# A change to a kernel

A Trainium2 kernel in Tile. Each change is traced through the code before it is run; then its result is given, and at the end why.

## The inputs

From the reference program:

~~~python
D_MODEL = 1024
BATCH = 1
SEQ = 512
DEPTH = 1
GRID_W = 64
CTX_LEN = 256
HEAD_DIM = 128
N_Q_HEADS = 4
N_KV_HEADS = 2
Q_PER_KV = N_Q_HEADS // N_KV_HEADS
ATTN_WIDTH = N_Q_HEADS * HEAD_DIM
KV_WIDTH = N_KV_HEADS * HEAD_DIM
AXIS_DIM = HEAD_DIM // 2
ROPE_THETA = 10000.0
Q_BLOCK = 128
CONV_WIDTH = D_MODEL - ATTN_WIDTH
CONV_K = 3
MIX_WIDTH = ATTN_WIDTH + CONV_WIDTH
Q_END = ATTN_WIDTH
K_END = Q_END + KV_WIDTH
KV_END = K_END + KV_WIDTH
CB_END = KV_END + CONV_WIDTH
CC_END = CB_END + CONV_WIDTH
IN_COLS = CC_END + CONV_WIDTH
N_EXPERTS = 32
TOP_K = 4
D_FF = D_MODEL
SWIGLU_LIMIT = 7.0
SWIGLU_ALPHA = 1.702
MOE_BLOCK = 128
N_MOD = 6
NORM_EPS = 1e-6
kernel_name = "hybrid_conv_gqa_moe_prefix_dit_block"
_first_inputs = setup_inputs
_narrow_inputs = setup_inputs
~~~

The reference program's inputs, by name, type and shape:

~~~text
x: float32 [1, 512, 1024]
c: float32 [1, 1024]
ctx: float32 [1, 256, 1024]
c_ctx: float32 [1024]
w_ada: float32 [1, 1024, 6144]
b_ada: float32 [1, 6144]
g_norm1: float32 [1, 1024]
g_norm2: float32 [1, 1024]
w_in: float32 [1, 1024, 2560]
g_q: float32 [1, 128]
g_k: float32 [1, 128]
w_conv: float32 [1, 3, 512]
w_out: float32 [1, 1024, 1024]
w_router: float32 [1, 1024, 32]
b_router: float32 [1, 32]
w_gate_up: float32 [1, 32, 1024, 2048]
b_gate_up: float32 [1, 32, 2048]
w_down: float32 [1, 32, 1024, 1024]
b_down: float32 [1, 32, 1024]
g_final: float32 [1024]
~~~

## The kernel

This version passes the check below. Parts that the changes do not touch are left out, as marked.

~~~python
from contextlib import ExitStack
import numpy as np
import concourse.bass as bass
import concourse.tile as tile
from concourse import mybir
from concourse._compat import with_exitstack
import concourse._compat as _compat
def _warn_once_fixed(msg, *args, **kwargs):
    kwargs.pop("level", None)
_compat.warn_once_per_call_stack = _warn_once_fixed
_compat.log.warn_once_per_call_stack = _warn_once_fixed
try:
    bass.log.warn_once_per_call_stack = _warn_once_fixed
except Exception:
    pass
F32 = mybir.dt.float32
F32R = mybir.dt.float32r
BF16 = mybir.dt.bfloat16
I32 = mybir.dt.int32
U32 = mybir.dt.uint32
AF = mybir.ActivationFunctionType
OP = mybir.AluOpType
AX = mybir.AxisListType
PSUM = bass.MemoryType.PSUM
DRAM = bass.MemoryType.DRAM
ENG = mybir.EngineType
P = 128
D = 1024
KC = D // P
SEQ = 512
NT = SEQ // P
CTX = 256
NC_T = CTX // P
HD = 128
NQ = 4
NKV = 2
NK = (SEQ + CTX) // P
E = 32
TOPK = 4
NOV = 16
LIN = 8.0
EPS = 1e-6
LIMIT = 7.0
ALPHA = 1.702
SCALE = HD ** -0.5
RING = 3
RING2 = 4
RING3 = 1
ROWS_AT = 13
ON_POOL = (6, 8, 10, 12)
BIAS_AT = (26, 40, 43)
HL = 6
PLAN = ("a0 a1 ctx a2 a3 a4 a5 a6 a7 kv0 xa kv1 xb small q0 r0 r1 q1 r2 r3 cc0 cc1 r4 r5 cx0 r6 r7 r8 cx1 r9 r10 r11 cb0 "
        "r12 r13 r14 cb1 r15 w01 w00 w11 w10")
SPREAD = {10: 5, 11: 6}
SPREAD_END = {3: 0, 4: 1, 8: 2, 9: 3, 10: 4, 11: 7}
SAFE = "the value is built on chip from counts and stays in the range"
def raw_ap(t, offset, dims):
    return bass.AP(tensor=t.tensor, offset=t.offset + offset, ap=dims)
@with_exitstack
def dit_block(ctx, tc, x, c, cx, c_ctx, w_ada, b_ada, g_norm1, g_norm2, w_in, g_q, g_k, w_conv, w_out,
# ... lines 62 to 64 left out
    V, S, G, T, DQ = nc.vector, nc.scalar, nc.gpsimd, nc.tensor, nc.sync
    cst = ctx.enter_context(tc.tile_pool(name="cst", bufs=1))
    ringp = ctx.enter_context(tc.tile_pool(name="ring", bufs=RING))
    hlp = ctx.enter_context(tc.tile_pool(name="hl", bufs=HL))
    xp = ctx.enter_context(tc.tile_pool(name="xp", bufs=1))
    psA = ctx.enter_context(tc.tile_pool(name="psA", bufs=1, space=PSUM))
    psT = ctx.enter_context(tc.tile_pool(name="psT", bufs=1, space=PSUM))
    dram = ctx.enter_context(tc.tile_pool(name="dram", bufs=1, space=DRAM))
    ctx.enter_context(tc.manual_schedule())
    def pair(tag):
        return psA.tile([P, 2, 512], F32, name=tag)
    def bank(tag=None):
        state["bank"] += 1
        return psT.tile([P, 512], F32, name=tag or "TV"[state["bank"] % 2])
    def flat(ap):
        return ap.rearrange("p a b -> p (a b)")
    plan, chunks = [], {}
    state = {"next": 0, "ring": [ringp] * RING, "slot": 0, "bank": 0, "summed": False, "late": 0}
    def add(key, ap, shape):
        plan.append((key, ap, shape))
    def fetch():
        i = state["next"]
        if i >= len(plan):
            return
        key, ap, shape = plan[i]
        if key[0] == "sum" and not state["summed"]:
            state["late"] += 1
            return
        state["next"] += 1
        if callable(ap):
            ap()
            fetch()
            return
        pool = state["ring"][state["slot"] % len(state["ring"])]
        state["slot"] += 1
        t = pool.tile([P, 2048], F32, name="raw")
        if key[0] == "sum":
            ap = ACC[ap * P:(ap + 1) * P, :]
        if key[0] == "rows":
            ap = H2[ap * 2 * P:(ap + 1) * 2 * P, :].rearrange("(t p) d -> p t d", p=P)
        DQ.dma_start(t[:, 0:shape[0]] if len(shape) == 1 else t.rearrange("p (a b) -> p a b", a=shape[0]), ap)
        chunks[key] = t
    def split(key, into=None, eng=V):
        t = chunks.pop(key)
        res = []
        for h in range(2):
            src = t[:, h * 1024:(h + 1) * 1024]
            if into is None:
                hi = hlp.tile([P, 1024], F32R, name="hi")
                lo = hlp.tile([P, 1024], F32R, name="lo")
            else:
                hi, lo = into[:, 2 * h, :], into[:, 2 * h + 1, :]
            S.activation(hi, src, AF.Copy)
            eng.tensor_sub(lo, src, hi)
            res.append((hi, lo))
        fetch()
        return res
    def mm3(o, lh, ll, rh, rl, start, stop):
        T.matmul(o, lh, rh, start=start, stop=False)
        T.matmul(o, lh, rl, start=False, stop=False)
        T.matmul(o, ll, rh, start=False, stop=stop)
    ident = cst.tile([P, P], F32)
    iota = cst.tile([P, P], F32)
    rank = cst.tile([P, NT, E], F32)
    tokp1 = cst.tile([P, NT], F32)
    p513 = cst.tile([P, 1], F32)
    ones_bf = cst.tile([P, P], BF16)
    ones_r = cst.tile([P, P], F32R)
    ones_f = ones_r.bitcast(F32)
    spread = cst.tile([E, 2 * E + 2], F32)
    Ej = cst.tile([P, NT * TOPK, E], F32)
    rk = cst.tile([P, NT * TOPK], F32)
    gates = cst.tile([P, NT * TOPK], F32)
    Mk = cst.tile([P, NT, E], BF16)
    mcol = cst.tile([P, 16], F32)
    front, early = ExitStack(), ExitStack()
    ep = early.enter_context(tc.tile_pool(name="ep", bufs=1, side="right"))
    fp = front.enter_context(tc.tile_pool(name="fp", bufs=1))
    t4 = front.enter_context(tc.tile_pool(name="t4", bufs=3))
    crows = fp.tile([16, P], F32, name="crows", tag="oh")
    DQ.dma_start(crows[0:8, :], c.rearrange("b (k n) -> (b k) n", n=P))
    S.dma_start(crows[8:16, :], c_ctx.rearrange("(k n) -> k n", n=P))
    rows = fp.tile([64, P], F32, name="rows")
# ... lines 148 to 153 left out
    rg = ep.tile([P, 768], F32, name="rg")
    rope_t = rg[:, 0:512].rearrange("p (t c a f) -> p t c a f", t=NT, c=2, a=2)
    gqk = rg[:, 512:768].rearrange("p (a d) -> p a d", a=2)
    wr = fp.tile([P, KC, E], F32)
    br = fp.tile([P, E], F32)
    def load_ctx():
        t = fp.tile([P, NC_T, D], F32, name="ctx_t", tag="s8a")
        xs["ctx"] = t
        for i in range(NC_T):
            DQ.dma_start(t[:, i, :], cx[0, i * P:(i + 1) * P, :])
    def load_x(i0):
        if i0 == 0:
            xs["x"] = fp.tile([P, NT, D], F32, name="x_t", tag="s16x")
        for i in range(i0, i0 + 2):
            DQ.dma_start(xs["x"][:, i, :], x[0, i * P:(i + 1) * P, :])
    def load_small():
        DQ.dma_start(rg[:, 0:512], rope.rearrange("p t c a f -> p (t c a f)"))
        DQ.dma_start(gqk[:, 0, :], raw_ap(g_q, 0, [[0, P], [1, P]]))
        DQ.dma_start(gqk[:, 1, :], raw_ap(g_k, 0, [[0, P], [1, P]]))
        DQ.dma_start(wr, raw_ap(w_router, 0, [[E, P], [P * E, KC], [1, E]]))
        DQ.dma_start(br, raw_ap(b_router, 0, [[0, P], [1, E]]))
    def add_in(name, col, h):
        add((name, h), raw_ap(w_in, h * 4 * P * inp + col, [[inp, P], [P * inp, 4], [1, 512]]), [4, 512])
    def add_rest(*ids):
        for i in ids:
            hf, k = divmod(i, KC)
            add(("rest", i), raw_ap(w_ada, k * P * ada_w + 2048 + hf * 2048, [[ada_w, P], [1, 2048]]), [2048])
    def add_wo(n, h):
        add(("wo", n, h), raw_ap(w_out, h * 4 * P * D + n * 512, [[D, P], [P * D, 4], [1, 512]]), [4, 512])
    cols_of = {"kv": 512, "q": 0, "cc": 1536, "cx": 2048, "cb": 1024}
    for item in PLAN.split():
# ... lines 185 to 192 left out
        elif item[0] == "w":
            add_wo(int(item[1]), int(item[2]))
        else:
            add_in(item[:-1], cols_of[item[:-1]], int(item[-1]))
    def add_rows(e, s):
        i = e * 12 + s - ROWS_AT
        if i in (0, 1):
            add(("rows", i), i, [2, D])
# ... lines 201 to 215 left out
    warm = fp.tile([P, 1], F32)
    V.memset(warm, 0.0)
    S.activation(warm, warm, AF.Sigmoid)
    jp = t4.tile([P, P], I32, name="jp", tag="t4")
    G.iota(jp, pattern=[[1, P]], base=0, channel_multiplier=-1)
    V.tensor_scalar(ident, jp, 0.0, None, op0=OP.is_equal)
    tp = bank()
    T.transpose(tp[:, 0:16], crows, ident[0:16, 0:16])
    upper = fp.tile([P, P], BF16)
    V.tensor_scalar(upper, jp, 0.0, None, op0=OP.is_gt)
    V.memset(spread, 1.0)
    V.tensor_scalar(spread[:, 0:E], jp[0:E, 0:E], 0.0, None, op0=OP.is_gt)
    V.tensor_scalar(spread[:, E:2 * E], jp[0:E, 0:E], 0.0, None, op0=OP.is_equal)
    G.iota(iota, pattern=[[1, P]], base=0, channel_multiplier=0, allow_small_or_imprecise_dtypes=True)
    G.iota(tokp1, pattern=[[P, NT]], base=1, channel_multiplier=1, allow_small_or_imprecise_dtypes=True)
    G.iota(p513, pattern=[[0, 1]], base=SEQ + 1, channel_multiplier=1, allow_small_or_imprecise_dtypes=True)
    G.memset(ones_bf, 1.0)
    V.tensor_scalar(ones_r, jp, 0.0, 1.0, op0=OP.mult, op1=OP.add)
    def rnorm(name, ssq, n, width):
        hx = fp.tile([P, n], F32, name=name + "_h")
        y = fp.tile([P, n], F32, name=name + "_r")
        t = fp.tile([P, n], F32, name=name + "_t")
        newton(y, hx, t, ssq, n, width)
        return y
    def newton(*args):
        for _ in newton_steps(*args):
            pass
    def newton_steps(y, hx, t, ssq, n, width):
        V.tensor_scalar(hx, ssq, -0.5 / width, -0.5 * EPS, op0=OP.mult, op1=OP.add)
        yield
        V.tensor_scalar(t.bitcast(I32), hx.bitcast(I32), 1, None, op0=OP.logical_shift_right)
# ... lines 247 to 249 left out
        for _ in range(3):
            if n == 1:
                V.scalar_tensor_tensor(t, y, hx, y, op0=OP.mult, op1=OP.mult)
            else:
                V.tensor_mul(t, y, y)
                yield
# ... lines 256 to 259 left out
    ccol = fp.tile([P, 16], F32)
    V.tensor_copy(ccol, tp[:, 0:16])
    sg = fp.tile([P, 16], F32)
    S.activation(sg, ccol, AF.Sigmoid)
    sl = fp.tile([P, 2, KC], F32)
    V.tensor_mul(flat(sl), ccol, sg)
    c4 = fp.tile([P, KC, 4], F32R, name="c4", tag="e0")
    c4f = fp.tile([P, KC, 4], F32, name="c4f", tag="e1")
    slp = sl.rearrange("p a k -> p k a")
    V.tensor_copy(c4[:, :, 0:2], slp)
    V.tensor_sub(c4[:, :, 2:4], slp, c4[:, :, 0:2])
    G.memset(c4f, 0.0)
    G.tensor_copy(c4f[:, :, 0:2], slp)
    ssq = {"c": fp.tile([P, NC_T], F32, name="ssq_c"), "x": fp.tile([P, NT], F32, name="ssq_x")}
    def square(key, src, i, eng=S):
        j = t4.tile([P, D], F32, name="t4")
        v, total = src[:, i, :], ssq[key][:, i:i + 1]
        if eng is S:
            S.activation(j, v, AF.Square, accum_out=total)
        else:
            V.scalar_tensor_tensor(j, v, 1.0, v, op0=OP.mult, op1=OP.mult, accum_out=total)
    ad = [pair("S"), pair("J")]
    for k in range(KC):
        raw = chunks.pop(("ada", k))
        def whole(h):
            for n in range(2):
                T.matmul(ad[h][0:4, n, :], c4f[:, k, :], raw[:, h * 1024 + n * 512:h * 1024 + n * 512 + 512],
                         start=k == 0, stop=k == KC - 1)
        if k == 3:
            whole(0)
        else:
            hi = hlp.tile([P, 1024], F32R, name="hi")
            lo = hlp.tile([P, 1024], F32R, name="lo")
            S.activation(hi, raw[:, 0:1024], AF.Copy)
            V.tensor_sub(lo, raw[:, 0:1024], hi)
        whole(1)
        if k != 3:
            for w, last in ((hi, False), (lo, True)):
                for n in range(2):
                    T.matmul(ad[0][0:4, n, :], c4[:, k, :], w[:, n * 512:(n + 1) * 512],
                             start=(k == 0 and not last), stop=(k == KC - 1 and last))
        fetch()
        if k == 3:
            square("c", xs["ctx"], 0)
            square("c", xs["ctx"], 1)
            rc = rnorm("nc", ssq["c"], NC_T, D)
            for i in range(NC_T):
                V.tensor_scalar(xs["ctx"][:, i, :], xs["ctx"][:, i, :], rc[:, i:i + 1], None, op0=OP.mult)
            tp = bank()
            T.transpose(tp[:, 0:44], rows[0:44, :], ident[0:44, 0:44])
            cols = fp.tile([P, 44], F32)
            V.tensor_copy(cols, tp[:, 0:44])
    ctxt = xs["ctx"]
    mod4 = ep.tile([4, 2 * D], F32, name="mod4", tag="s8d")
    mod4b = t4.tile([4, 512], F32, name="t4")
    S.activation(mod4[:, D:2 * D], flat(ad[1][0:4]), AF.Copy)
    V.tensor_copy(mod4[:, 0:512], ad[0][0:4, 0, :])
    S.activation(mod4b, ad[0][0:4, 1, :], AF.Copy)
    kv_w = split(("kv", 0), eng=G)
    tp = bank()
    for i in range(16):
        src = mod4b[:, (i - 4) * P:(i - 3) * P] if 4 <= i < 8 else mod4[0:4, i * P:(i + 1) * P]
        T.transpose(tp[:, 4 * i:4 * i + 4], src, ident[0:4, 0:4])
    m4 = fp.tile([P, 16, 4], F32)
    V.tensor_copy(flat(m4), tp[:, 0:64])
    mod = fp.tile([P, 2, 16], F32)
    V.tensor_add(mod.rearrange("p a k -> p k a"), m4[:, :, 0:2], m4[:, :, 2:4])
    V.tensor_add(mod, mod, cols[:, None, 8:24].to_broadcast([P, 2, 16]))
    V.scalar_tensor_tensor(mod[:, :, 8:16], mod[:, :, 8:16], 1.0, cols[:, None, 0:8].to_broadcast([P, 2, 8]),
                           op0=OP.add, op1=OP.mult)
    hT = [(fp, ep)[i].tile([P, KC, SEQ], F32R, name=f"hT{i}", tag=f"s16h{i}") for i in range(2)]
    hcT = [ep.tile([P, KC, CTX], F32R, name=f"hcT{i}", tag=("s8b", "s8d")[i]) for i in range(2)]
    vrow = ep.tile([P, NK, 256], F32, name="vrow")
    def turn_rows(p_, src, n, k0):
        for kk in range(512 // (n * P)):
            for i in range(n):
                T.transpose(p_[:, (kk * n + i) * P:(kk * n + i + 1) * P], src[:, i, (k0 + kk) * P:(k0 + kk + 1) * P],
                            ident)
    def modulate(p_, n, cond, dst, k0):
        w = n * P
        per = 512 // w
        h32 = t4.tile([P, 512], F32, name="t4")
        for kk in range(per):
            k = k0 + kk
            S.activation(h32[:, kk * w:(kk + 1) * w], p_[:, kk * w:(kk + 1) * w], AF.Identity,
                         scale=mod[:, cond, 8 + k:9 + k], bias=mod[:, cond, k:k + 1])
        hv, lv = flat(dst[0][:, k0:k0 + per, :]), flat(dst[1][:, k0:k0 + per, :])
        V.tensor_copy(hv, h32)
        V.tensor_sub(lv, h32, hv)
    def proj_rows(tag, hs, toks, w, between=None):
        a = pair(tag)
        for k in range(KC):
            hi, lo = w[k // 2]
            sl_ = slice((k % 2) * 512, (k % 2) * 512 + 512)
            for n, t in enumerate(toks):
                ts_ = slice(t * P, (t + 1) * P)
                mm3(a[:, n, :], hs[0][:, k, ts_], hs[1][:, k, ts_], hi[:, sl_], lo[:, sl_], k == 0, k == KC - 1)
            if between:
                between(k)
        return a
    tabs = {}
    def make_tabs(g):
        t_ = fp.tile([P, 2, NT, P], F32, name="tabs", tag=f"mix{1 - g}")
        for cs in range(2):
            for t in range(NT):
                G.tensor_tensor(t_[:, cs, t, :].rearrange("p (h d f) -> p h d f", h=2, d=2),
                                gqk[:, g, :].rearrange("p (h d f) -> p h d f", h=2, d=2),
                                rope_t[:, t, cs, :, None, :].to_broadcast([P, 2, 2, 32]), op=OP.mult)
        tabs[g] = t_
    ssk = fp.tile([P, NK * NKV], F32)
    ssqh = fp.tile([P, NT * NQ], F32)
    def head_ss(dst, a, lo_, nh):
        sq = t4.tile([P, 2, nh, HD], F32, name="t4")
        S.activation(sq.rearrange("p a h d -> p a (h d)"), a[:, :, lo_:lo_ + nh * HD], AF.Square)
        V.tensor_reduce(dst, sq.rearrange("p a h d -> p (a h) d"), axis=AX.X, op=OP.add)
    def rope_pair(dst, a, lo_, nh, g, t0):
        src = a[:, :, lo_:lo_ + nh * HD]
        ca = t4.tile([P, 2, nh * HD], F32, name="t4")
        sb = t4.tile([P, 2, nh * HD], F32, name="t4")
        for dst_, cs in ((ca, 0), (sb, 1)):
            V.tensor_tensor(dst_.rearrange("p a (h d) -> p a h d", h=nh), src.rearrange("p a (h d) -> p a h d", h=nh),
                            tabs[g][:, cs, t0:t0 + 2, None, :].to_broadcast([P, 2, nh, HD]), op=OP.mult)
        cv = ca.rearrange("p a (h d f) -> p (a h) d f", d=2, f=32)
        sv = sb.rearrange("p a (h d f) -> p (a h) d f", d=2, f=32)
        dv = dst.rearrange("p a (h d f) -> p (a h) d f", d=2, f=32)
        V.tensor_sub(dv[:, :, 0, :], cv[:, :, 0, :], sv[:, :, 1, :])
        V.tensor_add(dv[:, :, 1, :], cv[:, :, 1, :], sv[:, :, 0, :])
    def kv_out(a, t0):
        kd = krow[:, t0:t0 + 2, :]
        if t0 < NT:
            rope_pair(kd, a, 0, NKV, 1, t0)
        else:
            V.tensor_tensor(kd.rearrange("p a (h d) -> p a h d", h=NKV),
                            a[:, :, 0:256].rearrange("p a (h d) -> p a h d", h=NKV),
                            gqk[:, 1, None, None, :].to_broadcast([P, 2, NKV, HD]), op=OP.mult)
        S.activation(vrow[:, t0:t0 + 2, :], a[:, :, 256:512], AF.Copy)
        head_ss(ssk[:, t0 * NKV:(t0 + 2) * NKV], a, 0, NKV)
    def k_norm():
        r = rnorm("rk", ssk, NK * NKV, HD)
        k3 = krow.rearrange("p a (h d) -> p (a h) d", h=NKV)
        V.tensor_tensor(k3, k3, r[:, :, None].to_broadcast([P, NK * NKV, HD]), op=OP.mult)
    def q_out(a, t0):
        rope_pair(qrow[:, t0:t0 + 2, :], a, 0, NQ, 0, t0)
        head_ss(ssqh[:, t0 * NQ:(t0 + 2) * NQ], a, 0, NQ)
    def rest(*ids):
        for i in ids:
            hf, k = divmod(i, KC)
            t = chunks.pop(("rest", i))
            v = acc[:, hf * 2048:(hf + 1) * 2048]
            if i < 8:
                V.scalar_tensor_tensor(v, t, sl[:, 0, k:k + 1], v, op0=OP.mult, op1=OP.add)
            else:
                S.activation(t, t, AF.Copy, scale=sl[:, 0, k:k + 1])
                G.tensor_add(v, v, t)
            fetch()
    xt = xs["x"]
    o = pair("J")
    turned = [bank(), bank(), o[:, 0, :], o[:, 1, :]]
    for i in range(4):
        turn_rows(turned[i], ctxt, NC_T, 2 * i)
# ... lines 420 to 427 left out
    for i in range(NT):
        if i == 3:
            S.activation(xt[:, i, :], xt[:, i, :], AF.Copy, scale=rx[:, i:i + 1])
        else:
            V.tensor_scalar(xt[:, i, :], xt[:, i, :], rx[:, i:i + 1], None, op0=OP.mult)
    make_tabs(1)
    AHEAD = 2
    def turn_ahead(k):
        if 0 <= k < KC:
            p_ = bank()
            turn_rows(p_, xt, NT, k)
            modulate(p_, NT, 0, hT, k)
# ... lines 440 to 442 left out
    krow = ep.tile([P, NK, 256], F32, name="krow", tag="s8b")
    kv_out(a, NT)
    a = a2
    acc = fp.tile([P, 4 * D], F32, name="acc", tag="s16x")
# ... lines 447 to 454 left out
    qrow = fp.tile([P, NT, 512], F32, name="qrow", tag="s8a")
# ... lines 456 to 463 left out
    qk = ep.tile([P, NQ * SEQ + NKV * NK * P], F32, name="qk")
    qT = qk[:, 0:4 * SEQ].rearrange("p (h t) -> p h t", h=NQ)
    kT = qk[:, 4 * SEQ:4 * SEQ + 2 * NK * P].rearrange("p (h t) -> p h t", h=NKV)
    ccf = ep.tile([P, 4, SEQ], F32, name="ccf", tag="s8d")
    ccs, cvl, yx = None, None, None
    def turn_k(t0):
        p_ = bank()
        for h in range(NKV):
            for i in range(2):
                T.transpose(p_[:, (2 * h + i) * P:(2 * h + i + 1) * P], krow[:, t0 + i, h * HD:(h + 1) * HD], ident)
        S.activation(kT[:, :, t0 * P:(t0 + 2) * P], p_.rearrange("p (h t) -> p h t", h=NKV), AF.Copy)
    def turn_q(t):
        p_ = bank()
        for h in range(NQ):
            T.transpose(p_[:, h * P:(h + 1) * P], qrow[:, t, h * HD:(h + 1) * HD], ident)
        S.activation(qT[:, :, t * P:(t + 1) * P], p_.rearrange("p (h t) -> p h t", h=NQ), AF.Copy)
    jobs = {}
    def conv_job(w, m):
        if m % 2 == 0:
            jobs["J"] = pair("J")
        o = jobs["J"][:, m % 2, :]
        for k in range(KC):
            hi, lo = w[k // 2]
            sl_ = slice((k % 2) * 512 + m * P, (k % 2) * 512 + (m + 1) * P)
            mm3(o, hi[:, sl_], lo[:, sl_], hT[0][:, k, :], hT[1][:, k, :], k == 0, k == KC - 1)
        return o
    def conv(m):
        u, y = ccf[:, m, :], yx[:, m // 2, m % 2 * 512:m % 2 * 512 + 512]
        cw = [cols[:, 24 + 4 * j + m:25 + 4 * j + m] for j in range(3)]
        S.activation(y, u, AF.Copy, scale=cw[1])
        V.scalar_tensor_tensor(y[:, 1:], u[:, :SEQ - 1], cw[0], y[:, 1:], op0=OP.mult, op1=OP.add)
        V.scalar_tensor_tensor(y[:, :SEQ - 1], u[:, 1:], cw[2], y[:, :SEQ - 1], op0=OP.mult, op1=OP.add)
    def gated(o, m):
        y = yx[:, m // 2, m % 2 * 512:m % 2 * 512 + 512]
        V.tensor_mul(y, o, y)
        S.activation(ccs[:, m, :], y, AF.Copy)
        V.tensor_sub(cvl[:, m, :], y, ccs[:, m, :])
    units = [(h, t) for t in range(NT) for h in range(NQ)]
    prob, stat, PT, mix, pv = {}, {}, {}, {}, {}
    def scores(u):
        h, t = units[u]
        av = flat(pair("S"))
        T.matmul(av[:, 0:512], qT[:, h, t * P:(t + 1) * P], kT[:, h // 2, 0:512], start=True, stop=True)
        T.matmul(av[:, 512:768], qT[:, h, t * P:(t + 1) * P], kT[:, h // 2, 512:768], start=True, stop=True)
        st = t4.tile([P, 4], F32, name="st", tag="st")
        V.tensor_reduce(st[:, 0:1], av[:, 0:768], axis=AX.X, op=OP.max)
        i = t * NQ + h
        V.tensor_scalar(st[:, 2:3], st[:, 0:1], rq[:, i:i + 1], -1.0, op0=OP.mult, op1=OP.mult)
        pr = ep.tile([P, 768], F32, name="pr", tag="rg")
        S.activation(pr, av[:, 0:768], AF.Exp, bias=st[:, 2:3], scale=rq[:, i:i + 1], accum_out=st[:, 3:4])
        prob[u], stat[u] = pr, st
    def norm_p(u):
        st, pr = stat.pop(u), prob[u]
        V.reciprocal(st[:, 3:4], st[:, 3:4])
        S.activation(pr, pr, AF.Copy, scale=st[:, 3:4])
    def turn_p(u):
        pr = prob.pop(u)
        p_ = flat(pair("R"))
        for i in range(NK):
            T.transpose(p_[:, i * P:(i + 1) * P], pr[:, i * P:(i + 1) * P], ident)
        PT[u] = xp.tile([P, NK, P], F32, name="PT", tag=("xh", "xl")[u % 2])
        S.activation(flat(PT[u]), p_[:, 0:768], AF.Copy)
    def values(u):
        h, t = units[u]
        pt = PT.pop(u)
        if h == 0:
            pv[t] = bank("V")
        for i in range(NK):
            T.matmul(pv[t][:, h * P:(h + 1) * P], vrow[:, i, (h // 2) * HD:(h // 2 + 1) * HD], pt[:, i, :],
                     start=i == 0, stop=i == NK - 1)
        if h == NQ - 1:
            p_ = pv.pop(t)
            mix[t] = fp.tile([P, 2, NQ * P], F32R, name="mix", tag=f"mix{t % 2}")
# ... lines 537 to 539 left out
    def halve(i):
        d = acc[:, i * 512:(i + 1) * 512]
        sp = halved[i] = t4.tile([P, 2, 512], F32R, name="t4")
        S.activation(sp[:, 0, :], d, AF.Copy)
        G.tensor_sub(sp[:, 1, :], d, sp[:, 0, :])
    def spread_rows(i):
        sp = halved.pop(i)
        p_ = bank("T")
        for part in range(2):
            T.matmul(p_, ones_r, sp[:, part, :], start=part == 0, stop=part == 1)
        S.activation(acc[:, i * 512:(i + 1) * 512], p_, AF.Copy)
    gt1, sh2, sc2, gt2 = (acc[:, i * D:(i + 1) * D] for i in range(4))
    crow = fp.tile([P, E], F32, name="crow", tag="e1")
    ssw = fp.tile([P, E], F32, name="ssw", tag="e0")
    def router_consts(part):
        p_ = bank("T")
        if part:
            T.matmul(p_[:, 0:E], ones_f, ssw, start=True, stop=True)
            V.tensor_add(crow, p_[:, 0:E], br)
            return
        for i in range(16):
            T.matmul(p_[:, 32 * i:32 * i + 32], acc[:, D + i * P:D + (i + 1) * P], ones_f[:, 0:32], start=True, stop=True)
        V.tensor_copy(mcol, p_[:, 0:512:32])
        V.scalar_tensor_tensor(mcol[:, 8:16], mcol[:, 8:16], 1.0, cols[:, 36:44], op0=OP.add, op1=OP.mult)
        sw = t4.tile([P, KC, E], F32, name="t4")
# ... lines 565 to 567 left out
    def out_job(t, o, n, part):
        ts_ = slice(t * P, (t + 1) * P)
        for k in (range(4, 8), range(4))[part]:
            hi, lo = wo[n][k // 4][k // 2 % 2]
            sl_ = slice((k % 2) * 512, (k % 2) * 512 + 512)
            if k < NQ:
                lh, ll = mix[t][:, 0, k * P:(k + 1) * P], mix[t][:, 1, k * P:(k + 1) * P]
            else:
                lh, ll = ccs[:, k - NQ, ts_], cvl[:, k - NQ, ts_]
            mm3(o[:, n, :], lh, ll, hi[:, sl_], lo[:, sl_], k == 4, k == 3)
    ss2 = fp.tile([P, NT, 2], F32)
    def residual(n, t, o):
        xv = x1[:, t, n * 512:(n + 1) * 512]
        tm = t4.tile([P, 512], F32, name="t4")
        V.tensor_tensor(tm, o[:, n, :], gt1[:, n * 512:(n + 1) * 512], op=OP.mult)
        V.tensor_add(xv, xv, tm)
    def square2(n, t):
        j = t4.tile([P, 512], F32, name="t4")
        S.activation(j, x1[:, t, n * 512:(n + 1) * 512], AF.Square, accum_out=ss2[:, t, n:n + 1])
    H2 = dram.tile([SEQ + P, D], F32, name="H2")
    ACC = dram.tile([SEQ + P, D], F32, name="ACC")
    pbs, r2s = {}, {}
    m8 = fp.tile([P, NT, 8], F32)
    i8 = fp.tile([P, NT, 8], U32)
    ix = fp.tile([P, NT, TOPK], F32)
    gsum = fp.tile([P, NT], F32)
    ssum = fp.tile([P, NT], F32)
    pick = fp.tile([P, NT, 2], F32)
    onehot = fp.tile([P, NT, P], F32, name="onehot", tag="oh")
    tabA = fp.tile([64, P], F32, name="tabA", tag="rows")
    def turn_x1(t, n, pa=None):
        if pa is None:
            pa = bank("T")
        for k in range(4):
            T.transpose(pa[:, k * P:(k + 1) * P], x1[:, t, (4 * n + k) * P:(4 * n + k + 1) * P], ident)
        S.activation(x1T[:, n * 512:(n + 1) * 512], pa, AF.Copy)
    def logits_of(t, tag, eng=V):
        pb = pbs[t] = bank(tag)
        for k in range(KC):
            T.matmul(pb[0:E, 0:P], wr[:, k, :], x1T[:, k * P:(k + 1) * P], start=k == 0, stop=k == KC - 1)
        if eng is S:
            S.activation(scr[0:E, 0:P], pb[0:E, 0:P], AF.Copy)
        else:
            V.tensor_copy(scr[0:E, 0:P], pb[0:E, 0:P])
    def inv_rms(t):
        V.tensor_add(ssum[:, t:t + 1], ss2[:, t, 0:1], ss2[:, t, 1:2])
        r2s[t] = rnorm(f"n2{t}", ssum[:, t:t + 1], 1, D)
    def rank_a(t):
        pb = pbs[t]
        js = slice(t * TOPK, (t + 1) * TOPK)
        lg = t4.tile([P, E], F32, name="lg", tag="lg", bufs=1)
        T.transpose(pb[:, 128:128 + E], scr[0:E, 0:P], ident[0:E, 0:E])
        V.scalar_tensor_tensor(lg, pb[:, 128:128 + E], r2s[t], crow, op0=OP.mult, op1=OP.add)
        if "lg" in dbg:
# ... lines 622 to 629 left out
    def rank_b(t):
        pb = pbs[t]
        js = slice(t * TOPK, (t + 1) * TOPK)
        pc = pb[:, 160:160 + E]
        T.matmul(pc, upper, Mk[:, t, :], start=True, stop=t == 0)
        for t2 in range(t):
            T.matmul(pc, ones_bf, Mk[:, t2, :], start=False, stop=t2 == t - 1)
        V.tensor_mul(pick[:, t, 0:1], Mk[:, t, 0:1], r2s[t])
        V.scalar_tensor_tensor(rank[:, t, :], pc, 1.0, Mk[:, t, :], op0=OP.add, op1=OP.mult)
# ... lines 639 to 643 left out
    def first_expert(t, gp, halves=(0, 1)):
        for k in range(4 * halves[0], 4 * halves[-1] + 4):
            T.matmul(gp[k // 4][:, (k % 4) * P:(k % 4 + 1) * P], x1[:, t, k * P:(k + 1) * P], onehot[:, t, :],
                     start=t == 0 and k % 4 == 0, stop=t == NT - 1 and k % 4 == 3, skip_group_check=True)
    def slots(t):
        pb = pbs[t]
# ... lines 650 to 661 left out
    def slots_sum(t):
        pb = pbs[t]
        vt = scr[:, 2 * P:4 * P].rearrange("p (j a e) -> p j a e", j=TOPK, a=2)
        for j in range(TOPK):
            T.matmul(pb[0:2 * E, 256:384], vt[:, j].rearrange("p a e -> p (a e)"), scr[:, (4 + j) * P:(5 + j) * P],
                     start=j == 0, stop=j == TOPK - 1)
        if t == 0:
            V.tensor_copy(tabA, pb[0:2 * E, 256:384])
        else:
            V.tensor_add(tabA, tabA, pb[0:2 * E, 256:384])
    def second_norm(t):
        h2 = t4.tile([P, D], F32, name="t4")
        S.activation(h2, x1[:, t, :], AF.Copy, scale=r2s[t])
        G.tensor_mul(h2, h2, sc2)
        G.tensor_add(h2, h2, sh2)
        G.dma_start(H2[t * P:(t + 1) * P, :], h2)
    steps = [("gu", e, h, j) if h < 2 else ("dn", e, j) for e in range(E) for h in range(3) for j in range(4)]
    parts = {}
    def ahead(i, eng=V):
        if i < len(steps):
            parts[i] = split(steps[i], eng=eng)
# ... lines 683 to 689 left out
    V.tensor_scalar(rq, rq, SCALE, None, op0=OP.mult)
# ... lines 691 to 698 left out
    zero = t4.tile([P, D], F32, name="t4")
# ... lines 700 to 702 left out
    for s in range(16):
# ... lines 704 to 706 left out
        scores(s)
        if s >= 13 and s % 2 == 1:
            rank_a((s - 13) // 2)
        if s >= 12 and s % 2 == 0:
            turn_x1((s - 12) // 2, 0)
        norm_p(s)
# ... lines 713 to 724 left out
        if s == 10:
            hx = ep.tile([P, 4, 1024], F32R, name="hx", tag="s16h1")
# ... lines 727 to 732 left out
        elif s < 6:
# ... lines 734 to 736 left out
            if s == 2:
                yx = fp.tile([P, 2, D], F32, name="yx", tag="s8a")
            conv(s - 2)
        elif s < 10:
            m = s - 6
            if m == 0:
                ccs = ep.tile([P, 4, SEQ], F32R, name="ccs", tag="s8d")
                cvl = ep.tile([P, 4, SEQ], F32R, name="cvl", tag="s8b")
# ... lines 745 to 750 left out
            if s == 9:
                x1 = fp.tile([P, NT, D], F32, name="x1", tag="s16h0")
                for t in range(NT):
                    G.dma_start(x1[:, t, :], x[0, t * P:(t + 1) * P, :])
                G.dma_start(yx[:, 1, :], raw_ap(g_norm2, 0, [[0, P], [1, D]]))
        else:
            t, n = divmod(s - 10, 2)
            if n == 0:
                jobs["J"] = pair("J")
            o = jobs["J"]
            out_job(t, o, n, 0)
            if n == 0 and t > 0:
                turn_x1(t - 1, 1)
                inv_rms(t - 1)
# ... lines 765 to 799 left out
    rp2 = right.enter_context(tc.tile_pool(name="rp2", bufs=RING2, reuse_waits="tile", side="right"))
    m1 = right.enter_context(tc.tile_pool(name="m1", bufs=1, reuse_waits="tile", side="right"))
    state["ring"] = [ringp] + [rp2] * RING2 + [ringp] * (RING - 1)
    state["slot"] = 1
    bias = m1.tile([P, D], F32R, name="bias")
    braw = m1.tile([P, D], F32, name="y", bufs=2)
    gt2r = m1.tile([P, D], F32, name="gt2r")
# ... lines 807 to 840 left out
    xh0 = xp.tile([P, KC, P], F32R, name="xh")
    xl0 = xp.tile([P, KC, P], F32R, name="xl")
    xf = [t4.tile([P, 4, P], F32, name="t4") for _ in range(2)]
# ... lines 844 to 906 left out
    def slot_table(pool, name, src, n):
        p_ = bank()
        T.transpose(p_[:, 0:2 * n], src, ident[0:2 * n, 0:2 * n])
        tb = cst.tile([P, 2 * n], F32, name=name + "_t")
        V.tensor_copy(tb, p_[:, 0:2 * n])
        ad_ = pool.tile([P, n], F32, name=name + "_a")
        V.tensor_scalar(ad_, tb[:, 0:n], 0.0, p513, op0=OP.is_equal, op1=OP.mult)
        idx = cst.tile([P, n], I32, name=name + "_i")
        V.scalar_tensor_tensor(idx, tb[:, 0:n], -1.0, ad_, op0=OP.add, op1=OP.add)
        return idx, tb[:, n:2 * n], tb[:, 0:n]
    selr = m1.tile([P, 2, E], F32R, name="selr")
    sgn = m1.tile([P, 1], F32, name="sgn")
    col = m1.tile([P, 2], F32, name="col")
    def biases():
        bhi = m1.tile([P, D], F32R, name="y", bufs=2)
        sel = t4.tile([P, 2, E], F32, name="t4")
# ... lines 923 to 931 left out
        V.scalar_tensor_tensor(bias, bhi, sgn, braw, op0=OP.mult, op1=OP.add)
    def biases_down(part):
        if part == 0:
            state["bd"] = m1.tile([P, D], F32, name="y", bufs=2)
            for q in range(4):
                G.dma_start(state["bd"][q * E:(q + 1) * E, :], b_down[0])
            ge = m2.tile([P, NT * TOPK, E], F32, name="ge", tag="back")
# ... lines 939 to 953 left out
        else:
            bhi = m1.tile([P, D], F32R, name="y", bufs=2)
            S.activation(bhi, state["bd"], AF.Copy)
            V.scalar_tensor_tensor(biasd, bhi, sgn, state["bd"], op0=OP.mult, op1=OP.add)
    def count_blocks(part):
        if part == 0:
# ... lines 960 to 962 left out
            nb = state["nb"] = m1.tile([E, 4], F32, name="nb")
# ... lines 964 to 972 left out
    nov = cst.tile([1, 2], I32)
    pblk = cst.tile([P, 2 * E + 2], F32)
# ... lines 975 to 994 left out
    m2 = left.enter_context(tc.tile_pool(name="m2", bufs=1, reuse_waits="tile"))
    biasd = m2.tile([P, D], F32R, name="biasd")
    gall = m2.tile([P, SEQ], F32R, name="gall")
    def gather(e):
        t = m1.tile([P, D], F32, name="xg")
        G.indirect_dma_start(out=t, out_offset=None, in_=H2[:, :],
                             in_offset=bass.IndirectOffsetOnAxis(ap=idx[:, e:e + 1], axis=0))
        xg[e] = t
    def turn_x(e):
        xh = xp.tile([P, KC, P], F32R, name="xh")
        xl = xp.tile([P, KC, P], F32R, name="xl")
# ... lines 1006 to 1015 left out
    def spots(e):
        oh = m1.tile([P, NT, 2, P], F32R, name="oh", tag="xg")
        for i in range(2):
            for t in range(NT):
                G.tensor_scalar(oh[:, t, i, :], iota, rank[:, t, e + i:e + i + 1], None, op0=OP.is_equal)
        state["oh"] = oh
        for i, pool in enumerate((xp, m3)):
            xT[e + i] = (pool.tile([P, KC, P], F32R, name="xh"), pool.tile([P, KC, P], F32R, name="xl"))
# ... lines 1024 to 1036 left out
    KSILU = float(LIMIT * ALPHA / (1.0 + np.exp(-LIMIT * ALPHA)))
    def swiglu(pool, src):
        sg_ = pool.tile([P, 512], F32, name="sg")
        S.activation(sg_, src[:, 0, :], AF.Silu, scale=ALPHA)
        lm = pool.tile([P, 512], F32, name="lm")
        V.tensor_scalar(lm, src[:, 1, :], LIMIT + 1.0, 1.0 - LIMIT, op0=OP.min, op1=OP.max)
        V.scalar_tensor_tensor(sg_, sg_, KSILU, lm, op0=OP.min, op1=OP.mult)
        return sg_
    def turn_a(e, h):
        t = act.pop((e, h))
        p_ = pair("J")[:, 0, :] if e == E - 1 else bank()
        for k in range(4):
            T.transpose(p_[:, k * P:(k + 1) * P], t[:, k * P:(k + 1) * P], ident)
        ah = m2.tile([P, 4, P], F32R, name="ah", bufs=2)
        al = m2.tile([P, 4, P], F32R, name="al", bufs=2)
        S.activation(flat(ah), p_, AF.Copy)
        V.tensor_sub(flat(al), p_, flat(ah))
        aT[e, h] = (ah, al)
    def scatter(y, ix_):
        G.indirect_dma_start(out=ACC[:, :], out_offset=bass.IndirectOffsetOnAxis(ap=ix_, axis=0),
                             in_=y, in_offset=None, compute_op=OP.add)
    G.tensor_scalar(gsl, gsl, 1.0 / ALPHA, None, op0=OP.mult)
    def weigh(y, a, g):
        for n in range(2):
            S.activation(y[:, n * 512:(n + 1) * 512], a[n], AF.Copy, scale=g)
        G.tensor_mul(y, y, gt2r)
    def overflow():
        ov = ExitStack()
        op_ = ov.enter_context(tc.tile_pool(name="op", bufs=1, reuse_waits="tile"))
        nv = nc.values_load(nov[0:1, 0:1], min_val=0, max_val=NOV, skip_runtime_bounds_check_because=SAFE)
        eti = op_.tile([1, NOV], I32, name="eti")
        with tc.If(nv > 0):
            n = NT * TOPK
            blk = op_.tile([P, 4, n], F32, name="blk")
# ... lines 1071 to 1074 left out
            rin = op_.tile([P, n], F32, name="rin")
            V.scalar_tensor_tensor(rin, blk[:, 0, :], -float(P), rk, op0=OP.mult, op1=OP.add)
            pe = op_.tile([P, n, E], F32, name="pe")
# ... lines 1078 to 1083 left out
            for i in range(n):
                vt = op_.tile([P, 2, NOV], F32, name="vt", bufs=2)
# ... lines 1086 to 1089 left out
                R = op_.tile([P, P], F32, name="R", bufs=2)
                V.tensor_scalar(R, iota, rin[:, i:i + 1], None, op0=OP.is_equal)
                T.matmul(p_[0:2 * NOV, 0:P], flat(vt), R, start=i == 0, stop=i == n - 1)
            tbo = op_.tile([2 * NOV, P], F32, name="tbo")
# ... lines 1094 to 1101 left out
            w1 = op_.tile([1, NOV, E], F32, name="w1")
            w2 = op_.tile([1, NOV, E], F32, name="w2")
# ... lines 1104 to 1107 left out
            et = op_.tile([1, NOV], F32, name="et")
            V.tensor_reduce(et, w1, axis=AX.X, op=OP.add)
            V.tensor_copy(eti, et)
            with tc.For_i(0, nv, 1):
                ev = nc.values_load(eti[0:1, 0:1], engines=[ENG.Pool], min_val=0, max_val=E - 1,
                                    skip_runtime_bounds_check_because=SAFE)
                t = op_.tile([P, D], F32, name="xo")
                G.indirect_dma_start(out=t, out_offset=None, in_=H2[:, :],
                                     in_offset=bass.IndirectOffsetOnAxis(ap=ixo[:, 0:1], axis=0))
                xf = op_.tile([P, KC, P], F32, name="xf")
# ... lines 1118 to 1123 left out
                bt = op_.tile([1, 2 * D], F32, name="bt")
                G.dma_start(bt, b_gate_up[0, bass.ds(ev, 1), :])
                V.tensor_scalar(bt[:, D:2 * D], bt[:, D:2 * D], 1.0, None, op0=OP.add)
                af = op_.tile([P, KC, P], F32, name="af")
                for h in range(2):
                    a = pair("J")
                    for j in range(4):
                        m, k0 = j % 2, j // 2 * 4
                        wt = op_.tile([P, 4, 512], F32, name="wt")
# ... lines 1133 to 1146 left out
                for j in range(4):
                    wt = op_.tile([P, 2, D], F32, name="wt")
# ... lines 1149 to 1154 left out
                y = op_.tile([P, D], F32, name="xo")
                weigh(y, (a[:, 0, :], a[:, 1, :]), gto[:, 0:1])
                scatter(y, ixo[:, 0:1])
                for tab, dt in ((ixo, I32), (gto, F32), (eti, I32)):
                    tm = op_.tile([tab.shape[0], NOV - 1], dt, name="shift", bufs=2)
# ... lines 1160 to 1162 left out
    fin = m2.tile([P, 16], F32, name="fin")
    outs, yy = [], []
    halves = [slice(n * 512, (n + 1) * 512) for n in range(2)]
    def last_rows(n, c_):
        y = m1.tile([P, 512], F32, name="y", bufs=2)
        yh = m2.tile([P, 512], F32R, name="ah", bufs=2)
        yl = m2.tile([P, 512], F32R, name="al", bufs=2)
        V.scalar_tensor_tensor(y, dn[E - 1][n], gsl[:, E - 1:E], gt2r[:, c_], op0=OP.mult, op1=OP.mult)
        S.activation(yh, y, AF.Copy)
        yy.append((y, yh, yl))
    def bias_out(t):
        for n in range(2):
            T.matmul(outs[t][n], gall[:, t * P:(t + 1) * P], biasd[:, n * 512:(n + 1) * 512], start=True, stop=False)
    for i in range(3, len(steps)):
        e, s = divmod(i, 12)
        def prepare():
            if s == 9:
                turn_a(e, 1)
            ahead(i + 2, G if i + 2 in ON_POOL else V)
            if i + 2 - ROWS_AT in (0, 1):
                q = i + 2 - ROWS_AT
                src = chunks.pop(("rows", q))
                for t in range(2):
                    v = src[:, t * D:(t + 1) * D]
                    S.activation(rows2[:, 2 * q + t, 0, :], v, AF.Copy)
                    (V, G)[t].tensor_sub(rows2[:, 2 * q + t, 1, :], v, rows2[:, 2 * q + t, 0, :])
                fetch()
# ... lines 1190 to 1204 left out
        if s == 4 and e == E - 1:
            back = m2.tile([P, NT, P], F32R, name="back")
# ... lines 1207 to 1213 left out
        if s == 11 and e < E - 1:
            y = m1.tile([P, D], F32, name="y", bufs=2)
# ... lines 1216 to 1226 left out
        if i == 6:
            overflow()
            m3 = left.enter_context(tc.tile_pool(name="m3", bufs=1, reuse_waits="tile"))
            rows2 = m3.tile([P, NT, 2, D], F32R, name="rows2")
            rp3 = left.enter_context(tc.tile_pool(name="rp3", bufs=RING3, reuse_waits="tile"))
# ... lines 1232 to 1236 left out
    junk = m1.tile([P, D], F32, name="junk", tag="xg")
# ... lines 1238 to 1251 left out
    def plus(t):
        for n, c_ in enumerate(halves):
            V.tensor_add(zs[t][:, c_], zs[t][:, c_], outs[t][n])
            S.activation(junk[:, c_], zs[t][:, c_], AF.Square, accum_out=fsq[:, n, t:t + 1])
            yield
    fsq = m2.tile([P, 2, NT], F32, name="fsq")
    def scaled(t0, n):
        V.tensor_add(fin[:, t0:t0 + n], fsq[:, 0, t0:t0 + n], fsq[:, 1, t0:t0 + n])
        yield
        yield from newton_steps(fin[:, 4 + t0:4 + t0 + n], fin[:, 8 + t0:8 + t0 + n], fin[:, 12 + t0:12 + t0 + n],
                                fin[:, t0:t0 + n], n, D)
    def finish(t):
        z, r = zs[t], fin[:, 4 + t:5 + t]
        ways = [slice(D, 2 * D)] if t else [slice(D, D + 512), slice(D + 512, 2 * D)]
        for w in ways:
            if t < 3:
                S.activation(z[:, w], z[:, w], AF.Copy, scale=r)
            else:
                V.scalar_tensor_tensor(z[:, w], z[:, 0:D], r, gain, op0=OP.mult, op1=OP.mult)
            DQ.dma_start(out[0, t * P:(t + 1) * P, w.start - D:w.stop - D], z[:, w])
    def in_turn(*gens):
        gens = list(gens)
        while gens:
            for g in list(gens):
                if next(g, gens) is gens:
                    gens.remove(g)
    def later(n, gen):
        for _ in range(n):
            yield
        yield from gen
# ... lines 1282 to 1289 left out
_INS = ["x", "c", "ctx", "c_ctx", "w_ada", "b_ada", "g_norm1", "g_norm2", "w_in", "g_q", "g_k", "w_conv", "w_out",
        "w_router", "b_router", "w_gate_up", "b_gate_up", "w_down", "b_down", "g_final"]
def rope_table():
    grid_w, axis_dim = 64, HD // 2
    t = np.arange(SEQ)
    inv = np.power(np.float32(10000.0), -np.arange(0, axis_dim, 2, dtype=np.float32) / np.float32(axis_dim))
    ang = np.stack([(t // grid_w).astype(np.float32)[:, None] * inv, (t % grid_w).astype(np.float32)[:, None] * inv], 1)
    tab = np.stack([np.cos(ang), np.sin(ang)], 1).astype(np.float32)
    return np.ascontiguousarray(tab.reshape(NT, P, 2, 2, axis_dim // 2).transpose(1, 0, 2, 3, 4))
def kernel(**inputs):
# ... lines 1300 to 1303 left out
    for name in _INS:
        a = np.ascontiguousarray(inputs[name])
        arrays[f"in_{name}_dram"] = a
        args.append(nc.dram_tensor(f"in_{name}_dram", a.shape, mybir.dt.from_np(a.dtype), kind="ExternalInput").ap())
    tab = rope_table()
    arrays["in_rope_dram"] = tab
    args.append(nc.dram_tensor("in_rope_dram", tab.shape, F32, kind="ExternalInput").ap())
    args.append(nc.dram_tensor("out_0_dram", (1, SEQ, D), F32, kind="ExternalOutput").ap())
# ... lines 1312 to 1316 left out
~~~

## The check

Each version is built for the chip and then run in the instruction-level simulator with its race detector on. The run must end, and the outputs must be finite and agree with the reference within bounds. A version can fail by a data race, a semaphore race, a deadlock, NaN or inf, wrong values, a read of memory that it has not written, or a refusal by the build. The simulator fills memory that was never written with NaN and refuses most reads of bytes that still belong to an earlier tile. Tile gives a tile its slot at its first write; tiles of one tag take their slots in the order in which the code first writes them, while other ready work may be reordered; a deadlock over slots is found when the kernel is built.

## Change 1, to the kernel above

~~~diff
--- before.py
+++ after.py
@@ -263,13 +263,10 @@
     S.activation(sg, ccol, AF.Sigmoid)
     sl = fp.tile([P, 2, KC], F32)
     V.tensor_mul(flat(sl), ccol, sg)
-    c4 = fp.tile([P, KC, 4], F32R, name="c4", tag="e0")
-    c4f = fp.tile([P, KC, 4], F32, name="c4f", tag="e1")
+    c64 = fp.tile([P, KC, 64], F32, name="c64", tag="mix1")
     slp = sl.rearrange("p a k -> p k a")
-    V.tensor_copy(c4[:, :, 0:2], slp)
-    V.tensor_sub(c4[:, :, 2:4], slp, c4[:, :, 0:2])
-    G.memset(c4f, 0.0)
-    G.tensor_copy(c4f[:, :, 0:2], slp)
+    G.memset(c64, 0.0)
+    G.tensor_copy(c64[:, :, 0:2], slp)
     ssq = {"c": fp.tile([P, NC_T], F32, name="ssq_c"), "x": fp.tile([P, NT], F32, name="ssq_x")}
     def square(key, src, i, eng=S):
         j = t4.tile([P, D], F32, name="t4")
@@ -278,26 +275,18 @@
             S.activation(j, v, AF.Square, accum_out=total)
         else:
             V.scalar_tensor_tensor(j, v, 1.0, v, op0=OP.mult, op1=OP.mult, accum_out=total)
-    ad = [pair("S"), pair("J")]
+    quads, twos = pair("S")[:, 0, :], pair("J")
     for k in range(KC):
         raw = chunks.pop(("ada", k))
-        def whole(h):
-            for n in range(2):
-                T.matmul(ad[h][0:4, n, :], c4f[:, k, :], raw[:, h * 1024 + n * 512:h * 1024 + n * 512 + 512],
-                         start=k == 0, stop=k == KC - 1)
-        if k == 3:
-            whole(0)
+        if k % 2 == 0:
+            for j in range(4):
+                T.matmul(quads[32 * j:32 * j + 32, :], c64[:, k, 0:32], raw[:, j * 512:(j + 1) * 512],
+                         start=k == 0, stop=k == KC - 2)
         else:
-            hi = hlp.tile([P, 1024], F32R, name="hi")
-            lo = hlp.tile([P, 1024], F32R, name="lo")
-            S.activation(hi, raw[:, 0:1024], AF.Copy)
-            V.tensor_sub(lo, raw[:, 0:1024], hi)
-        whole(1)
-        if k != 3:
-            for w, last in ((hi, False), (lo, True)):
-                for n in range(2):
-                    T.matmul(ad[0][0:4, n, :], c4[:, k, :], w[:, n * 512:(n + 1) * 512],
-                             start=(k == 0 and not last), stop=(k == KC - 1 and last))
+            for j in range(4):
+                h, g = divmod(j, 2)
+                T.matmul(twos[64 * g:64 * g + 64, h, :], c64[:, k, :], raw[:, j * 512:(j + 1) * 512],
+                         start=k == 1, stop=k == KC - 1)
         fetch()
         if k == 3:
             square("c", xs["ctx"], 0)
@@ -310,20 +299,22 @@
             cols = fp.tile([P, 44], F32)
             V.tensor_copy(cols, tp[:, 0:44])
     ctxt = xs["ctx"]
-    mod4 = ep.tile([4, 2 * D], F32, name="mod4", tag="s8d")
-    mod4b = t4.tile([4, 512], F32, name="t4")
-    S.activation(mod4[:, D:2 * D], flat(ad[1][0:4]), AF.Copy)
-    V.tensor_copy(mod4[:, 0:512], ad[0][0:4, 0, :])
-    S.activation(mod4b, ad[0][0:4, 1, :], AF.Copy)
+    sums = ep.tile([P, 3, 512], F32, name="sums", tag="s8d")
+    S.activation(sums[:, 0, :], quads, AF.Copy)
+    V.tensor_copy(sums[:, 1, :], twos[:, 0, :])
+    S.activation(sums[:, 2, :], twos[:, 1, :], AF.Copy)
     kv_w = split(("kv", 0), eng=G)
-    tp = bank()
-    for i in range(16):
-        src = mod4b[:, (i - 4) * P:(i - 3) * P] if 4 <= i < 8 else mod4[0:4, i * P:(i + 1) * P]
-        T.transpose(tp[:, 4 * i:4 * i + 4], src, ident[0:4, 0:4])
-    m4 = fp.tile([P, 16, 4], F32)
-    V.tensor_copy(flat(m4), tp[:, 0:64])
+    o = pair("R")
+    tps = [bank(), o[:, 0, :], o[:, 1, :]]
+    for i in range(3):
+        for b in range(4):
+            T.transpose(tps[i][:, b * P:(b + 1) * P], sums[:, i, b * P:(b + 1) * P], ident)
     mod = fp.tile([P, 2, 16], F32)
-    V.tensor_add(mod.rearrange("p a k -> p k a"), m4[:, :, 0:2], m4[:, :, 2:4])
+    mv = mod.rearrange("p a (j b) -> p a j b", b=4)
+    V.tensor_copy(mv, tps[0].rearrange("p (b j r) -> p r j b", b=4, j=4)[:, 0:2])
+    for h in range(2):
+        V.tensor_add(mv[:, :, 2 * h:2 * h + 2, :], mv[:, :, 2 * h:2 * h + 2, :],
+                     tps[1 + h].rearrange("p (b g r) -> p r g b", b=4, g=2)[:, 0:2])
     V.tensor_add(mod, mod, cols[:, None, 8:24].to_broadcast([P, 2, 16]))
     V.scalar_tensor_tensor(mod[:, :, 8:16], mod[:, :, 8:16], 1.0, cols[:, None, 0:8].to_broadcast([P, 2, 8]),
                            op0=OP.add, op1=OP.mult)
~~~

### Trace

1. Hunks in order.
 - Hunk 1: `c4` (F32R, tag `e0`) and `c4f` (tag `e1`) go. `c64` [P, 8, 64] F32 in `fp` comes under tag `mix1`; GpSimd clears it and copies `slp` into columns 0:2.
 - Hunk 2: `ad` (pairs S and J, rows 0:4) becomes `quads` (bank 0 of pair S, four groups of 32 rows) and `twos` (pair J, two groups of 64 rows per bank). The F32R `hi`/`lo` split of `raw` goes.
 - Hunk 3: `mod4`, `mod4b` and `m4` go. `sums` [P, 3, 512] comes under `s8d`, followed by twelve 128x128 transposes into one `bank()` and pair R, and three Vector instructions that build `mod`.

2. `c64` slot. Is the `mix1` slot large enough? `c64` needs 8·64·4 = 2048 bytes a partition; `tabs` needs 2·4·128·4 = 4096 and `mix` needs 2·512·4 = 4096. The slot keeps its 4096 bytes. Among the printed lines, the first later user of the tag is `make_tabs(0)`, whose tag is `mix{1 - g}` = `mix1`. Its only printed call is `make_tabs(1)`, which takes `mix0`, so the call with 0 lies in left-out lines. `tabs[0]` multiplies `gqk` for queries and is used by `rope_pair` in `q_out`, after `mod`. The last read of `c64` is the k = 7 matmul, which needs nothing from `tabs`. No wait cycle forms over the slot.

3. Tags `e0` and `e1` remain for `ssw` and `crow`, 32·4 = 128 bytes each. The old `c4` was 8·4·4 = 128 bytes, so the sizes do not change. `m4` frees 256 bytes. No space question arises.

4. Contents of `c64`. `G.memset(c64, 0.0)` writes all 512 elements, then `G.tensor_copy(c64[:, :, 0:2], slp)` overwrites columns 0 and 1. Could different Q7 cores make this unordered? Both instructions cover the same partitions, each core its own 16, and the Trainium skill's GPSIMD page limits its hazard to partitions written by a different core. Tile also tracks the overlapping write. Columns 2..63 are zero, so no NaN enters the extra rows.

5. Matmul groups in `quads`. At k = 0, j = 0 writes rows 0:32, j = 1 rows 32:64, j = 2 rows 64:96 and j = 3 rows 96:128, each with `start=True` and 512 fp32 columns, exactly one bank. Does the start of j = 1 clear the bits of j = 0? The Trainium skill's PSUM page says `first_mm` clears the bank only over the 32-partition quadrants that the matmul writes. The four groups own distinct quadrants. At k = 2 and 4 there is no start; k = 6 = KC − 2 stops. All four groups see k = 0, 2, 4, 6.

6. Groups in `twos`. At k = 1, `divmod(j, 2)` gives j = 0: (0, 0), j = 1: (0, 1), j = 2: (1, 0), j = 3: (1, 1). Rows are 64g..64g+64 in bank h, so groups in one bank own quadrants {0,1} and {2,3}. Start is k = 1 and stop is k = 7. k = 3 and 5 accumulate. Each K chunk enters exactly one of the two sums.

7. Operand legality. Is an output at partition 96 with 32 rows allowed? The column tile follows from the output's start partition, and the Trainium skill's TensorE page names 0/32/64/96. M = 32 at 96 ends at 128; M = 64 starts at 0 or 64. Both operands are fp32 and contract over 128 partitions, so the row tile is always the full one. Same-bank writes from different column tiles are allowed; only different row tiles collide. One question stays: interleaved open groups in one bank carry no `skip_group_check`, whereas `first_expert` sets it. That loop starts once in a bank for several column ranges over the same quadrants. Here each region has its own start and stop, so a check that follows zero regions finds nothing. The check's exact granularity is not visible.

8. Ring and fetch order. `raw` is popped at each k, read by four matmuls, then `fetch()` runs as before. The slot that `fetch` reuses waits on readers already issued. The removed ScalarE/VectorE readers take their waits with them; the remaining reader, TensorE, is tracked. `hlp` tiles are now first written in `split(("kv", 0), eng=G)`, which writes `hi` before reading it.

9. PSUM tiles. `pair("S")[:, 0, :]` uses only the first bank; bank 1 is never read. `S.activation(sums[:, 0, :], quads, ...)` reads all 128 rows, and 4·32 = 128 rows were written. Each `twos[:, h, :]` reads 2·64 = 128 written rows. ScalarE reads S bank 0 and J bank 1 while VectorE reads J bank 0, so the banks differ.

10. `sums` slot. It takes 3·512·4 = 6144 bytes in `s8d`, whose `hcT1` takes 8·256·4 = 8192. `hcT1` is first written in `modulate`, after `mod` exists, hence after the transposes of `sums`. The former `mod4` had the same order. No reader of `sums` depends on `hcT1`.

11. Transposes. `tps` has one `bank()` as before, so the T/V alternation keeps its parity: calls 1, 2 and 3 give V, T, V. The earlier V tile was read by `V.tensor_copy(ccol, ...)`, long issued. Pair R is an existing tag (`turn_p`), so PSUM stays at 3·2 + 2 = 8 banks. Each transpose is 128x128 with the full fp32 `ident`, four to a bank. Could a later start spoil an earlier block in the same bank? It clears bits, not data, and nothing accumulates.

12. Index check. `tps[0]` holds, at free index b·128 + 32j + r, the value of row 32j + r and column b·128 + p of that row, which is ada column j·512 + b·128 + p. `"p (b j r) -> p r j b"` with r taken 0:2 gives [P, 2, 4, 4]; `mv[a, j, b]` is `mod[a, 4j + b]`. The old code had block i = 4j + b, so it matches. For `tps[1 + h]`, free index b·128 + 64g + r is column (2h + g)·512 + b·128 + p. `mv[:, :, 2h:2h+2, :]` has shape [P, 2, 2, 4] against "p r g b" [P, 2, 2, 4]. With h = 1, b = 3, g = 1 the target is mod index 15 and the source is column block 15. Correct.

13. Vector operands. The copy reads PSUM with three free dims and writes fp32 SBUF. The adds have one PSUM input and one SBUF input, in place at identical addresses. Rows r = 0 and 1 are `c` and `c_ctx`, the order of `slp`. The bias add and the `1 + scale` step follow unchanged.

14. Precision. The old path added F32R products of hi and lo parts; the new one multiplies full fp32 for every chunk. Rounding can only differ slightly, with no dropped term: even sums plus odd sums cover k = 0..7.

15. Names. The printed code has no later read of `ad`, `mod4`, `m4` or `c4`. `o` is rebound by `o = pair("J")` before its next use. Pair R's next writer must wait for the h = 0 and h = 1 adds, which are already issued and depend only on earlier work.

16. Weighing. No certain fault appears. The riskiest new access is the set of four open groups in one bank of `quads`, with outputs at partitions up to 96; `twos` shares banks in the same way. `start=k == 0` on disjoint 32-row quadrants closes it by the zero-region rule, leaving only the group accounting as residual doubt. The forecast is a pass.

Verdict before the run: it passes the check (chance of passing: 83 in 100).

### Result

The version passed the check. It also gave the right result on a Trainium2 chip.

## Why change 1 passed

A near version deadlocked:

~~~text
DeadlockException: Deadlock detected!
Tile V_2473 (needed by I-2474, InstMatmult from kernel.py::952) is waiting for a slot of tag 'V' (without tag= or offset=, a tile's tag is its name) of pool 'psT' (bufs=1); all of that tag's slots are held by V_2340.
Tile raw_2502 (needed by I-2503, InstDMACopy from kernel.py::105) is waiting for a slot of tag 'raw' (without tag= or offset=, a tile's tag is its name) of pool 'ring' (bufs=3); all of that tag's slots are held by raw_2198, raw_2276, raw_2358.
If the tiles on a line above must be live at the same time, raise bufs= for their tag or give some of them another tag.
  line 1302, in kernel: with tile.TileContext(nc) as tc:
~~~

From that version to this one:

~~~diff
--- before.py
+++ after.py
@@ -305,5 +305,6 @@
     S.activation(sums[:, 2, :], twos[:, 1, :], AF.Copy)
     kv_w = split(("kv", 0), eng=G)
-    tps = [bank(), bank(), pair("R")[:, 0, :]]
+    o = pair("R")
+    tps = [bank(), o[:, 0, :], o[:, 1, :]]
     for i in range(3):
         for b in range(4):
~~~

The fragile line is `tps = [bank(), o[:, 0, :], o[:, 1, :]]`. `bank` counts every call and names an untagged tile `"TV"[state["bank"] % 2]`. The printed calls up to here number three in both the earlier kernel and this one, giving V, T, V. Every later untagged call therefore keeps its tag. Pair R supplies the other two banks without advancing the counter.

The near version called `bank()` twice here. The fourth call took T, and every later untagged tile swapped tags, while explicit calls such as `bank("V")` and `bank("T")` stayed fixed. `psT` has `bufs=1`, so an untagged tile can then want the bank that a long-lived tile holds. The message fits this: V_2473, needed by a matmul, waits for tag `V`, held by V_2340. The DMA of raw_2502 waits as well, with all three `ring` slots held.

By its position, the matmul likely lies in the left-out start of `count_blocks`. The holder is not named by code; it is likely a tile kept in `pbs` or `pv`. The rule comes from the code and the message: one slot per tag, and a counter that sets the tags.

The trace in hindsight. The forecast was right. Step 11 decided it: three calls "give V, T, V" and the alternation "keeps its parity", recounted as true. It did not say what a changed parity would cost. Step 16 is not false, since step 11 had closed the rotation for this version, but it weighs too narrowly where it leaves only the group accounting "as residual doubt": the near run shows that the shared T/V rotation was the fragile part, kept safe by making one `bank()` call here. Step 2's "No wait cycle forms over the slot" rested partly on the left-out `make_tabs(0)` call. The result settles that doubt and those of steps 5 to 7, the interleaved groups and the output at partition 96, for the build, the simulator and, by its right result, the chip.

To carry over. When a change adds or removes calls to a helper that rotates single-slot PSUM tags by a counter, count the calls before and after. If the parity changes, trace later untagged tiles against the explicitly tagged, long-lived ones.
